# A change to a kernel

A Trainium2 kernel in Tile for eight cores. Each change is traced through the code before it is run; then its result is given, and at the end why.

## The inputs

From the reference program:

~~~python
D_MODEL = 1024
BATCH = 1
SEQ = 256
DEPTH = 2
DEC_BATCH = 1
DEC_SEQ = 1024
PAST_LEN = 256
GRID_W = 64
N_HEADS = 8
QK_NOPE = 64
QK_ROPE = 32
QK_DIM = QK_NOPE + QK_ROPE
V_HEAD = 64
Q_LORA = 384
KV_LORA = 256
CONV_CH = 512
CONV_K = 3
FNET_GROUPS = 4
N_EXPERTS = 16
EXPERT_FF = 512
CAPACITY_FACTOR = 2
ROPE_THETA = 10000.0
EPS = 1e-6
Q_BLOCK = 128
IN0_COLS = Q_LORA + KV_LORA + QK_ROPE + 3 * CONV_CH
MIX0_OUT = N_HEADS * V_HEAD + CONV_CH
kernel_name = 'hybrid_mla_shortconv_fnet_ec_diffusion_step'
~~~

The reference program's inputs, by name, type and shape, before any split over the cores:

~~~text
x_prompt: bfloat16 [1, 256, 1024]
x_sample: bfloat16 [1, 1024, 1024]
c: bfloat16 [1, 1024]
cache_c_kv_l0: bfloat16 [1, 256, 256]
cache_k_rope_l0: bfloat16 [1, 256, 32]
c_ctx: bfloat16 [1024]
norm1_l0: bfloat16 [1024]
norm2_l0: bfloat16 [1024]
w_mod_l0: bfloat16 [1024, 6144]
b_mod_l0: bfloat16 [6144]
w_in_l0: bfloat16 [1024, 2208]
q_a_norm_l0: bfloat16 [384]
w_q_up_l0: bfloat16 [384, 768]
q_norm_l0: bfloat16 [96]
kv_a_norm_l0: bfloat16 [256]
w_kv_up_l0: bfloat16 [256, 1024]
k_norm_l0: bfloat16 [96]
conv_w_l0: bfloat16 [3, 512]
w_o_l0: bfloat16 [1024, 1024]
w_router_l0: bfloat16 [1024, 16]
w_gate_l0: bfloat16 [16, 1024, 512]
w_up_l0: bfloat16 [16, 1024, 512]
w_down_l0: bfloat16 [16, 512, 1024]
norm1_l1: bfloat16 [1024]
norm2_l1: bfloat16 [1024]
w_mod_l1: bfloat16 [1024, 6144]
b_mod_l1: bfloat16 [6144]
w_f_l1: bfloat16 [1024, 1024]
w_router_l1: bfloat16 [1024, 16]
w_gate_l1: bfloat16 [16, 1024, 512]
w_up_l1: bfloat16 [16, 1024, 512]
w_down_l1: bfloat16 [16, 512, 1024]
~~~

## The kernel

This version passes the check below. Parts that the changes do not touch are left out, as marked.

~~~python
import numpy as np
import ml_dtypes
from concourse import mybir
import concourse.bass as bass
BF = mybir.dt.bfloat16
F16 = mybir.dt.float16
F32 = mybir.dt.float32
AF = mybir.ActivationFunctionType
ALU = mybir.AluOpType
AX = mybir.AxisListType.X
G8 = [list(range(8))]
EIGHT = ("core_a", "core_b", "hbm")
# ... lines 13 to 23 left out
def _tables():
    tok = np.arange(1024)
    row, col = tok // 64, tok % 64
    inv = 10000.0 ** (-np.arange(0, 16, 2, dtype=np.float32) / 16)
    ang = np.concatenate([row[:, None] * inv, col[:, None] * inv], -1).astype(np.float32)
# ... lines 29 to 35 left out
    ropek = rope[:, 64:128].copy()
# ... lines 37 to 79 left out
def kernel(tc, ins, outs):
    nc = tc.nc
    V, A, P, T, S = nc.vector, nc.scalar, nc.gpsimd, nc.tensor, nc.sync
    dump = DUMP if DUMP is not None else (lambda *a: None)
    tb = _tables()
    dr = {k: nc.inline_tensor(np.ascontiguousarray(v), name="tab_" + k) for k, v in tb.items()}
# ... lines 86 to 88 left out
        S.dma_start(out=gbuf[0 if ap.dtype == F32 else 1][0:ap.shape[0], 0:ap.shape[-1]], in_=ap)
    def coll(out, in_, repeat=None, rearrange=None):
        with tc.collective(replica_groups=G8, shared_outs=[out], sems=1) as cc:
            (r,) = cc.sems
            inc = cc.remote_dma_broadcast_einops(out, in_, remote_sem=r, repeat=repeat, rearrange=rearrange)
            cc.wait_inc(r, inc, acquire=[out])
    AG = "R p f -> S p R f"
    A2A = "R p S f -> S p R f"
    with tc.sbuf_pool(name="persist", bufs=1) as pp, tc.psum_pool(name="psum", bufs=1) as pq:
        def ps(tag, dt=F32, n=512, bufs=None):
            b = bufs or {"a": 3, "b": 3, "c": 2}[tag]
            return pq.tile([128, n], dt, name="ps_" + tag, tag=tag, bufs=b)
        f32c = pp.tile([128, 140], F32, name="f32c")
        S.dma_start(out=f32c[:], in_=dr["f32c"][:, :])
        I32, LATE, LATEP = f32c[:, 0:128], f32c[:, 128:136], f32c[:, 136:140]
        Ib = pp.tile([128, 128], BF, name="Ib")
        V.tensor_copy(Ib[:], I32)
        c16 = pp.tile([128, 384], F16, name="c16")
        P.dma_start(out=c16[:], in_=dr["c16"][:, :])
        I16, UT16, IO16 = c16[:, 0:128], c16[:, 128:256], c16[:, 256:384]
# ... lines 109 to 119 left out
        S.dma_start(out=vecA[0:8, :], in_=ins["c_ctx"][:].rearrange("(a p) -> a p", p=128))
        S.dma_start(out=vecA[8:16, :], in_=ins["c"][0, :].rearrange("(a p) -> a p", p=128))
# ... lines 122 to 126 left out
        row = 0
        vrow = {}
        def vload(name, ap, n, eng):
            nonlocal row
            eng.dma_start(out=vecr[row:row + n, :], in_=ap.rearrange("(a p) -> a p", p=128))
            vrow[name] = row
            row += n
# ... lines 134 to 154 left out
        T.transpose(vps[:, 0:16], vecA[:], Ib[0:16, 0:16])
        V.tensor_copy(vca[:], vps[:, 0:16])
        def load_vec():
# ... lines 158 to 162 left out
            T.transpose(vps[:, 0:126], vecr[0:126, :], Ib[0:126, 0:126])
            T.transpose(vps[:, 126:128], vecQ[:], Ib[0:2, 0:2])
# ... lines 165 to 169 left out
        A.activation(th[:], cview, AF.Tanh, scale=0.5)
        V.scalar_tensor_tensor(out=sil[:], in0=th[:], scalar=1.0, in1=cview, op0=ALU.add, op1=ALU.mult)
        silv = sil[:].rearrange("p (c k) -> p k c", c=2)
        V.tensor_scalar(out=cs4[:, :, 0:2], in0=silv, scalar1=0.5, scalar2=None, op0=ALU.mult)
        V.scalar_tensor_tensor(out=cs4[:, :, 2:4], in0=silv, scalar=0.5, in1=cs4[:, :, 0:2], op0=ALU.mult, op1=ALU.subtract)
# ... lines 175 to 177 left out
        def modulation(l, pool, mid=None):
            wm = pool.tile([128, 8, 768], BF, name="wm", tag="wm")
            for hh in range(4):
                S.dma_start(out=wm[:, 2 * hh:2 * hh + 2, :], in_=ins[f"w_mod_l{l}"][256 * hh:256 * hh + 256, :].rearrange("(k p) f -> p k f", p=128))
            if l == 0:
                vps = ps("c", BF, 1024)
                T.transpose(vps[:, 0:14], vecC[:], Ib[0:14, 0:14])
# ... lines 185 to 194 left out
            V.tensor_tensor(out=mt[:], in0=mt[:], in1=mpv[:, :, 2:4], op=ALU.add)
            V.tensor_tensor(out=mt[:], in0=mt[:], in1=bc(vc(f"bm{l}", 6), 2, 2), op=ALU.add)
            coll(modall[l][:], mt[:].rearrange("p i c -> p (i c)"), repeat=AG)
            m48 = modall[l][:].rearrange("p r (i c) -> p (r i) c", c=2)
            def mk(i, sc, nn):
                V.tensor_scalar(out=amod[l][i][:], in0=m48[:, 8 * sc:8 * sc + 8, :], scalar1=1.0, scalar2=None, op0=ALU.add)
# ... lines 201 to 206 left out
            return m48
        xT = [pp.tile([128, 8, 160], F32, name=f"xres{i}") for i in range(2)]
        wg = wu = wd = None
        ew = {}
        def load_gate_up(l, pool, i):
            for nm, w in (("wg", "w_gate"), ("wu", "w_up")):
                t_ = pool.tile([128, 8, 512], BF, name=f"{nm}{i}", tag=f"{nm}{i}")
                S.dma_start(out=t_[:], in_=ins[f"{w}_l{l}"][i].rearrange("(k p) f -> p k f", p=128))
                ew[nm, i] = t_
        def load_down(l, pool):
            for i in range(2):
                t_ = pool.tile([128, 4, 1024], BF, name=f"wd{i}", tag=f"wd{i}")
                S.dma_start(out=t_[:], in_=ins[f"w_down_l{l}"][i].rearrange("(k p) f -> p k f", p=128))
                ew["wd", i] = t_
        wrA = [pp.tile([128, 8, 2, 16], F32, name=f"wrA{l}") for l in (0, 1)]
        sel = pp.tile([96, 32], BF, name="sel")
        for t3 in range(3):
            V.tensor_copy(sel[32 * t3:32 * t3 + 32, :], I32[32 * t3:32 * t3 + 32, 32 * t3:32 * t3 + 32])
# ... lines 225 to 233 left out
        def moe_pre(l):
            m48 = modall[l][:].rearrange("p r (i c) -> p (r i) c", c=2)
# ... lines 236 to 238 left out
            for k in range(8):
                T.matmul(pr[0:16, 0:2], wr[l][:, k, :], m48[:, 24 + k, :], start=(k == 0), stop=(k == 7))
            dg = pp.tile([16, 2, 16], F32, name=f"dg{l}")
            V.tensor_tensor(out=dg[:], in0=bc(I32[0:16, 0:16], 1, 2), in1=bc(pr[0:16, 0:2], 2, 16), op=ALU.mult)
# ... lines 243 to 246 left out
        attn_phase(tc, nc, ins, outs, env)
# ... lines 248 to 250 left out
        ftg = tc.sbuf_pool(name="ft", bufs=1)
        env["ft"] = ftg.__enter__()
        moe_phase(tc, nc, ins, outs, 0, env)
# ... lines 254 to 257 left out
        moe_phase(tc, nc, ins, outs, 1, env)
# ... lines 259 to 262 left out
def attn_phase(tc, nc, ins, outs, env):
    e = K()
    e.__dict__.update(env)
    V, A, P, T, S = e.V, e.A, e.P, e.T, e.S
    pp, ps, coll, AG, A2A, ones, I32, Ib, dr, pid, vc, dump = (
        e.pp, e.ps, e.coll, e.AG, e.A2A, e.ones, e.I32, e.Ib, e.dr, e.pid, e.vc, e.dump)
    recv = tc.sbuf_pool(name="recv", bufs=1)
    with recv as rp:
# ... lines 271 to 291 left out
        gcs = rp.tile([128, 4, 164], F32, name="gcs")
        cu = rp.tile([128, 4, 164], F32, name="cu")
        gbs = rp.tile([128, 4, 164], F32, name="gbs")
        cs_ = rp.tile([128, 4, 130], F32, name="cs_")
# ... lines 296 to 298 left out
        def conv_tile(i, part):
# ... lines 300 to 309 left out
            A.copy(gcs[:, i], pb3[:, 0:164])
            A.copy(gbs[:, i], pb3[:, 328:492])
            V.tensor_tensor(out=cu[:, i], in0=pb3[:, 164:328], in1=gcs[:, i], op=ALU.mult)
            wv = vc("cw", 12).rearrange("p (j t) -> p j t", t=4)
            tmp = gcs[:, i]
# ... lines 315 to 319 left out
            for j in (1, 2):
                V.scalar_tensor_tensor(out=acc, in0=cp_[:, i, j:j + n], scalar=wv[:, j, i:i + 1], in1=acc, op0=ALU.mult, op1=ALU.add)
            V.tensor_tensor(out=acc, in0=acc, in1=gbs[:, i, c0_:c0_ + n], op=ALU.mult)
            for src, n, o0, c0_, hc, mc in ((cs_, 128, 32, 0, 128, 0),):
# ... lines 324 to 328 left out
                for j in (1, 2):
                    P.tensor_scalar(out=tmp[:, 0:n], in0=src[:, i, j:j + n], scalar1=wv[:, j, i:i + 1], scalar2=None, op0=ALU.mult)
                    P.tensor_tensor(out=acc, in0=acc, in1=tmp[:, 0:n], op=ALU.add)
# ... lines 332 to 334 left out
        with tc.sbuf_pool(name="pa", bufs=1) as pa:
            with tc.manual_schedule(engines={mybir.EngineType.Pool, mybir.EngineType.SP, mybir.EngineType.PE}):
# ... lines 337 to 342 left out
                def x1_transposes():
                    for kk in range(2):
                        xv = xps[kk][:].rearrange("p (k f) -> p k f", k=4)
                        for k in range(4):
                            T.transpose(xv[:, k, 0:128], X1[:, 512 * kk + 128 * k:512 * kk + 128 * k + 128], Ib[:])
                m48 = e.modulation(0, pa, x1_transposes)
# ... lines 349 to 352 left out
                dump("m48", e.modall[0][:])
# ... lines 354 to 394 left out
                A.activation(ss[:], ss[:], AF.Sqrt, bias=e.epst[:], scale=1.0 / 1024)
                V.reciprocal(ss[:], ss[:])
                D12 = pa.tile([128, 164], F32, name="D12")
                V.tensor_scalar(out=D12[:, 0:128], in0=I32, scalar1=ss[:, 0:1], scalar2=None, op0=ALU.mult)
                V.tensor_scalar(out=D12[0:36, 128:164], in0=I32[0:36, 0:36], scalar1=ss[0:36, 1:2], scalar2=None, op0=ALU.mult)
# ... lines 400 to 403 left out
                A.copy(rb[:], rbp[:, 0:164])
                hf = pa.tile([128, 8, 164], F32, name="hf", tag="t1")
                xn = pa.tile([128, 8, 164], F32, name="xn", tag="t2")
                for kk in range(2):
                    xv = xps[kk][:].rearrange("p (k f) -> p k f", k=4)
                    for k in range(4):
                        T.transpose(xv[:, k, 128:164], X2[:, 512 * kk + 128 * k:512 * kk + 128 * k + 128], Ib[0:36, 0:36])
                    ks = slice(4 * kk, 4 * kk + 4)
                    A.copy(xTb[:, ks, :], xv[:, :, 0:164])
                    V.tensor_tensor(out=xn[:, ks, :], in0=xv[:, :, 0:164], in1=bc(rb[:], 1, 4), op=ALU.mult)
                am = e.amod[0][0]
                for k in range(8):
                    for c0, n, cd in SEG:
                        if k % 2 == 0:
                            V.tensor_scalar(out=hf[:, k, c0:c0 + n], in0=xn[:, k, c0:c0 + n], scalar1=am[:, k, cd:cd + 1], scalar2=m48[:, k, cd:cd + 1], op0=ALU.mult, op1=ALU.add)
                        else:
                            A.activation(hf[:, k, c0:c0 + n], xn[:, k, c0:c0 + n], AF.Identity, scale=am[:, k, cd:cd + 1], bias=m48[:, k, cd:cd + 1])
                    if k % 2 == 0:
                        A.copy(hhi[:, k, :], hf[:, k, :])
# ... lines 423 to 444 left out
            with tc.manual_schedule(engines={mybir.EngineType.Pool, mybir.EngineType.SP}):
# ... lines 446 to 462 left out
                for i in range(3):
                    V.tensor_scalar(out=cqf[:, i], in0=cqv[:, i], scalar1=vc("qa", 3)[:, i:i + 1], scalar2=None, op0=ALU.mult)
                    A.activation(cqh[:, i], cqv[:, i], AF.Copy, scale=vc("qa", 3)[:, i:i + 1])
# ... lines 466 to 469 left out
                sp = ps("c")
                for i in range(2):
                    T.matmul(sp[:, 0:164], ones[:], sqa[:, 3 + i, :], start=(i == 0), stop=(i == 1))
                rr = pa.tile([128, 164], F32, name="rr")
                A.activation(rr[:], sp[:, 0:164], AF.Sqrt, bias=e.epst[:], scale=1.0 / 256)
# ... lines 475 to 477 left out
                A.copy(cqh[:, 3:5], cqf[:, 3:5])
# ... lines 479 to 482 left out
                A.copy(kr[:], ckv_[0:64, 2])
# ... lines 484 to 488 left out
                A.copy(kpe[64:96, :], kpp[64:96, 0:164])
                def rms_rows(sq, extra, bias, name):
# ... lines 491 to 494 left out
                    for xi, (w, x_) in enumerate(extra):
                        T.matmul(st[0:8, 0:164], w, x_, start=False, stop=(xi == len(extra) - 1))
                    rs = pa.tile([8, 164], F32, name="rs" + name)
                    A.activation(rs[:], st[0:8, 0:164], AF.Sqrt, bias=bias, scale=1.0 / 96)
# ... lines 499 to 510 left out
                for g0, g1 in ((0, 3), (3, 6), (6, 8)):
# ... lines 512 to 521 left out
                    P.tensor_tensor(out=qt[64:96, g0:g1], in0=qt[64:96, g0:g1], in1=qr[64:96, g0:g1], op=ALU.add)
                qs = pa.tile([96, 8, 328], F16, name="qs")
                for g0, g1, rv in rms_rows(sq, [(epsw[:], sqa[:, i, :]) for i in range(3)], eps2[0:8], "q"):
                    V.tensor_tensor(out=qt[0:96, g0:g1], in0=qt[0:96, g0:g1], in1=rv[0:96], op=ALU.mult)
                    A.copy(qs[:, g0:g1, 0:164], qt[0:96, g0:g1])
                    P.tensor_tensor(out=qs[:, g0:g1, 164:328], in0=qt[0:96, g0:g1], in1=qs[:, g0:g1, 0:164], op=ALU.subtract)
                coll(qin[0:96], qs[:], rearrange=A2A)
                ctp = ps("c", BF, 1024)
                for t in range(2):
                    for k in range(2):
                        T.transpose(ctp[:, 256 * k + 128 * t:256 * k + 128 * t + 128], cx[:, t, 128 * k:128 * k + 128], Ib[:])
# ... lines 533 to 535 left out
                for t in range(2):
                    T.transpose(krp[0:32, 128 * t:128 * t + 128], cx[:, t, 256:288], Ib[:])
                krc = pa.tile([32, 256], F32, name="krc")
                A.copy(krc[:], krp[0:32, 0:256])
# ... lines 540 to 543 left out
                A.copy(kcf[0:64, :], kps[0:64, 0:256])
# ... lines 545 to 550 left out
                A.activation(rkc[:], rps[0:96, 0:256], AF.Sqrt, bias=e.epst[0:96], scale=1.0 / 96)
# ... lines 552 to 561 left out
                A.copy(vctx[:, :, 0:64], vpv)
# ... lines 563 to 580 left out
                for g0, g1, rv in rms_rows(sqk, [(ones[0:32, 0:8], sqkr[:])], e.epst[0:8], "k"):
                    V.tensor_tensor(out=kt[:, g0:g1], in0=kt[:, g0:g1], in1=rv[0:96], op=ALU.mult)
                    A.copy(ks_[:, g0:g1, 0:164], kt[:, g0:g1])
                    V.tensor_tensor(out=ks_[:, g0:g1, 164:328], in0=kt[:, g0:g1], in1=ks_[:, g0:g1, 0:164], op=ALU.subtract)
                coll(kin[0:96], ks_[:], rearrange=A2A)
# ... lines 586 to 588 left out
                for dst, c0, n in ((vs, 0, 128), (vsp, 130, 32)):
# ... lines 590 to 596 left out
                    A.copy(dst[:, :, 0:64], vv)
                    V.tensor_tensor(out=dst[:, :, 64:128], in0=vv, in1=dst[:, :, 0:64], op=ALU.subtract)
                coll(vin[:, :, 0:128], vs[:], rearrange=A2A)
                coll(vpin[:], vsp[:], rearrange=A2A)
                for a_ in range(4):
                    S.dma_start(out=vpp[32 * a_:32 * a_ + 32, :, 0:128], in_=vpin[:, a_::4, :])
                tp = ps("c")
                for i in range(2):
                    T.matmul(tp[0:32, 128 * i:128 * i + 128], cqf[:, 3 + i, 130:162], I32, start=True, stop=True)
                T.matmul(tp[0:32, 256:288], kr[0:32, 130:162], I32[0:32, 0:32], start=True, stop=True)
                oc = rp.tile([32, 288], BF, name="oc")
                ocr = rp.tile([32, 8, 288], BF, name="ocr")
                A.copy(oc[:], tp[0:32, 0:288])
                coll(ocr[:], oc[:], repeat=AG)
                S.dma_start(out=outs[2][0].rearrange("(r p) f -> p r f", p=32), in_=ocr[:, :, 0:256])
                S.dma_start(out=outs[3][0].rearrange("(r p) f -> p r f", p=32), in_=ocr[:, :, 256:288])
        env["ewg"] = tc.sbuf_pool(name="ew", bufs=1, side="right")
# ... lines 614 to 617 left out
        with tc.sbuf_pool(name="pb", bufs=1) as pb:
# ... lines 619 to 641 left out
            def max_rows(blk):
                nq = 4 if blk < 2 else 2
                mp_ = ps("b")
                for i in range(nq):
                    T.matmul(mp_[0:97, 128 * i:128 * i + 128], mxp[:, 4 * blk + i, :], I32, start=True, stop=True)
# ... lines 647 to 651 left out
            def score(blk, ki):
                if ki == 0:
                    PTs[blk] = pb.tile([128, 10, 512], F16, name="PT", tag="PT", bufs=2)
                if blk < 2:
# ... lines 656 to 660 left out
                    else:
                        cs = slice(128 * (ki - 8), 128 * (ki - 8) + 128)
                        kh, kl, kh96 = kctx[0:97, 0, cs], kctx[0:96, 1, cs], kctx[0:96, 0, cs]
                else:
                    N = 256
                    qhi, qlo, qhi96 = qpr[0:97, 0, :], qpr[0:96, 1, :], qpr[0:96, 0, :]
                    cs = slice(128 * ki, 128 * ki + 128)
# ... lines 668 to 672 left out
                A.activation(PTs[blk][:, ki, 0:N], st[:, 0:N], AF.Exp, scale=SCALE)
# ... lines 674 to 695 left out
            def wo_part(ks, first, last):
                for m0 in (0, 3, 6):
                    n = min(3, 8 - m0)
                    if first:
                        wacc[m0] = ps("a")
                    wv_ = wacc[m0][:, 0:160 * n].rearrange("p (m t) -> p m t", t=160)
                    for k in ks:
                        for m in range(m0, m0 + n):
                            T.matmul(wv_[:, m - m0], wo[:, k, 128 * m:128 * m + 128], ohi[:, k, :], start=(first and k == ks[0] and m == m0), stop=False)
                            T.matmul(wv_[:, m - m0], wo[:, k, 128 * m:128 * m + 128], olo[:, k, :], start=False, stop=(last and k == ks[-1] and m == m0 + n - 1))
                    if last:
                        for m in range(m0, m0 + n):
                            for c164, nn, c160, cd in OWN:
                                V.scalar_tensor_tensor(out=e.xT[0][:, m, c160:c160 + nn], in0=wv_[:, m - m0, c160:c160 + nn], scalar=m48[:, 16 + m, cd:cd + 1],
                                                       in1=xTb[:, m, c164:c164 + nn], op0=ALU.mult, op1=ALU.add)
            e.moe_pre(0)
            with tc.manual_schedule(engines={mybir.EngineType.PE}):
# ... lines 713 to 737 left out
            coll(opin[:], osp[:], rearrange=A2A)
            coll(oin[:], osend[:], rearrange=A2A)
# ... lines 740 to 743 left out
            for k2 in range(2):
                tp = ps("b")
                tv = tp[:, 0:320].rearrange("p (k t) -> p k t", t=160)
                for q in range(2):
                    k = 2 * k2 + q
                    T.transpose(tv[:, q, 32:160], oin[:, 2 * k:2 * k + 2, :].rearrange("p a b -> p (a b)"), I32)
                    T.transpose(tv[:, q, 0:32], opin[:, 2 * k:2 * k + 2, :].rearrange("p a b -> p (a b)"), I32[0:32, 0:32])
                ks = slice(2 * k2, 2 * k2 + 2)
                A.copy(ohi[:, ks], tv)
                V.tensor_tensor(out=olo[:, ks], in0=tv, in1=ohi[:, ks], op=ALU.subtract)
            wo_part((0, 1, 2, 3), False, True)
            dump("x1", e.xT[0][:])
def finish_o(V, A, pb, o, dst, n, m):
    rc = pb.tile([128, 3], F32, name="rc", tag="rc", bufs=4)
    ot = pb.tile([128, 3, 64], F32, name="ot", tag="ot", bufs=4)
    V.reciprocal(rc[0:n, 0:m], o[:, :, 128])
    A.copy(ot[0:n, 0:m], o[:, :, 64:128])
    V.tensor_tensor(out=ot[0:n, 0:m], in0=ot[0:n, 0:m], in1=o[:, :, 0:64], op=ALU.add)
    V.tensor_tensor(out=dst, in0=ot[0:n, 0:m], in1=bc(rc[0:n, 0:m], 2, 64), op=ALU.mult)
def moe_phase(tc, nc, ins, outs, l, env):
    e = K()
    e.__dict__.update(env)
    V, A, P, T, S = e.V, e.A, e.P, e.T, e.S
    ps, coll, AG, A2A, ones, I32, I16, Ib, ones16, UT16, dump = (
        e.ps, e.coll, e.AG, e.A2A, e.ones, e.I32, e.I16, e.Ib, e.ones16, e.UT16, e.dump)
    x1, x2 = e.xT
    ew = e.ew
    m48 = e.modall[l][:].rearrange("p r (i c) -> p (r i) c", c=2)
    am = e.amod[l][1]
    with tc.sbuf_pool(name=f"moe{l}", bufs=1) as pm:
        spm = tc.manual_schedule(engines={mybir.EngineType.SP, mybir.EngineType.PE, mybir.EngineType.DVE, mybir.EngineType.Activation})
        spm.__enter__()
        if l == 0:
            cd = env["ft"].tile([128, 2, 512], F16, name="cd")
            S.dma_start(out=cd[:], in_=e.dr["cdsd"][:, :, :])
            env["ftcd"] = (cd, env["ft"].tile([128, 2, 4, 512], F16, name="shr"))
        sq = pm.tile([128, 8, 160], F32, name="sq", tag="sq")
        sqp = pm.tile([128, 3, 160], F32, name="sqp")
        x16 = pm.tile([128, 8, 160], F16, name="x16", tag="x16")
        lgT = ps("c")
        st = ps("c")
        tp1, tp2 = ps("a", F16, 1024), ps("a", F16, 1024)
        for gi, (g0, g1) in enumerate(((0, 3), (3, 6), (6, 8))):
            A.activation(sq[:, g0:g1], x1[:, g0:g1], AF.Square)
            V.tensor_reduce(out=sqp[:, gi], in_=sq[:, g0:g1].rearrange("p k t -> p t k"), axis=AX, op=ALU.add)
            P.tensor_copy(x16[:, g0:g1], x1[:, g0:g1])
            for k in range(g0, g1):
                T.matmul(lgT[0:32, 0:160], e.wrA[l][:, k].rearrange("p c f -> p (c f)"), x1[:, k, :], start=(k == 0), stop=(k == 7))
        for gi in range(3):
            for cd, c0 in ((0, 0), (1, 32)):
                T.matmul(st[:, cd:cd + 1], sqp[:, gi, c0:c0 + 128], ones[:, 0:1], start=(gi == 0 and cd == 0), stop=(gi == 2 and cd == 1))
        lgs = pm.tile([32, 160], F32, name="lgs")
        V.tensor_copy(lgs[:], lgT[0:32, 0:160])
        lgp = ps("c")
        lgv = lgp[:, 0:64].rearrange("p (c f) -> p c f", c=2)
        for cd, c0 in ((0, 0), (1, 32)):
            T.matmul(lgp[:, 32 * cd:32 * cd + 32], lgs[:, c0:c0 + 128], I32[0:32, 0:32], start=True, stop=True)
        for k in range(8):
            T.transpose(tp2[0:32, 128 * k:128 * k + 128], x16[:, k, 0:32], I16)
        for k in range(8):
            T.transpose(tp1[:, 128 * k:128 * k + 128], x16[:, k, 32:160], I16)
        r = pm.tile([128, 2], F32, name="r")
        V.tensor_scalar(out=r[:], in0=st[:, 0:2], scalar1=1.0 / 1024, scalar2=EPS, op0=ALU.mult, op1=ALU.add)
        P.tensor_tensor(out=r[:], in0=r[:], in1=e.nhalf[:], op=ALU.pow)
        lt = pm.tile([128, 2, 16], F32, name="lt")
        sm = pm.tile([128, 4], F32, name="sm")
        affs = pm.tile([128, 8, 4], F32, name="affs")
        for cd in range(2):
            V.scalar_tensor_tensor(out=lt[:, cd], in0=lgv[:, cd, 16 * cd:16 * cd + 16], scalar=r[:, cd:cd + 1], in1=e.rB[l][:, 16 * cd:16 * cd + 16], op0=ALU.mult, op1=ALU.add)
        V.tensor_reduce(out=sm[:, 0:2], in_=lt[:], axis=AX, op=ALU.max, negate=True)
        V.tensor_tensor(out=lt[:], in0=lt[:], in1=bc(sm[:, 0:2], 2, 16), op=ALU.add)
        A.activation(lt[:], lt[:], AF.Exp)
        V.tensor_reduce(out=sm[:, 2:4], in_=lt[:], axis=AX, op=ALU.add)
        V.reciprocal(sm[:, 2:4], sm[:, 2:4])
        for cd in range(2):
            V.tensor_scalar(out=affs[:, :, 2 - 2 * cd:4 - 2 * cd], in0=lt[:, cd].rearrange("p (s i) -> p s i", i=2), scalar1=sm[:, 2 + cd:3 + cd], scalar2=None, op0=ALU.mult)
        affr = pm.tile([128, 8, 4], F32, name="affr")
        coll(affr[:], affs[:], rearrange=A2A)
        dump(f"affr{l}", affr[:])
        ut = pm.tile([128, 1024], F16, name="ut", tag="x16")
        up = pm.tile([32, 1024], F16, name="up", tag="up")
        V.tensor_scalar(out=up[:], in0=tp2[0:32, :], scalar1=r[0:32, 0:1], scalar2=None, op0=ALU.mult)
# ... lines 826 to 831 stand in the diff
        coll(hs[:], ut[:], repeat=AG)
        coll(hp8[:], up[:], repeat=AG)
        for a_ in range(4):
            S.dma_start(out=hp2[32 * a_:32 * a_ + 32], in_=hp8[:, a_::4, :])
        if l == 0:
            fourier_tables(tc, nc, ins, env, hp2[:, 0, 0:8])
        row = pm.tile([128, 2, 1024], F32, name="row", tag="row")
        rowp = pm.tile([128, 2, 256], F32, name="rowp")
        x3s = pm.tile([128, 3, 32], BF, name="x3s")
        rem = pm.tile([128, 32], F32, name="rem")
        X3 = pm.tile([96, 128], BF, name="X3")
        af = affr[:].rearrange("p s c -> p (s c)")
        V.tensor_copy(x3s[:, 0], af)
        V.tensor_tensor(out=rem[:], in0=af, in1=x3s[:, 0], op=ALU.subtract)
        V.tensor_copy(x3s[:, 1], rem[:])
        V.tensor_tensor(out=x3s[:, 2], in0=rem[:], in1=x3s[:, 1], op=ALU.subtract)
        xtp = ps("a", BF, 1024)
        T.transpose(xtp[0:96, 0:128], x3s[:].rearrange("p a b -> p (a b)"), Ib[:])
        V.tensor_copy(X3[:], xtp[0:96, 0:128])
        def rows(i):
            for hh in range(2):
                rp = ps("a")
                for jj in range(4):
                    q = 4 * (4 * hh + jj) + i
                    T.matmul(rp[:, 128 * jj:128 * jj + 128], e.sel[:, q:q + 1].broadcast_to([96, 128]), X3[:], start=True, stop=True)
                A.copy(row[:, i, 512 * hh:512 * hh + 512], rp[:])
        if l == 0:
            frow = fourier_rows(tc, nc, env, pm)
        rows(0)
        rpp = ps("a")
        for i in range(2):
            for j in range(8):
                T.matmul(rpp[:, 256 * i + 32 * j:256 * i + 32 * j + 32], e.sel[:, 4 * j + 2 + i:4 * j + 3 + i].broadcast_to([96, 128]), X3[:, 0:32], start=True, stop=True)
        A.copy(rowp[:].rearrange("p i f -> p (i f)"), rpp[:])
        rows(1)
        cpp = ps("c")
        for q in range(2):
            for i in range(2):
                T.matmul(cpp[:, 2 * q + i:2 * q + i + 1], rowp[0:1, i, 128 * q:128 * q + 128], ones[0:1, 0:1], start=True, stop=True)
        colp = pm.tile([128, 4], F32, name="colp")
        chl = pm.tile([128, 4, 2], BF, name="chl")
        ahl = x3s[:, 0:2].rearrange("p h (s c) -> p s c h", c=4)
        rk = ps("c")
        Sm = pm.tile([128, 2, 8, 128], F16, name="Sm", tag="Sm")
        Smp = pm.tile([128, 2, 2, 32], F16, name="Smp")
        SmT = pm.tile([128, 2, 1024], F16, name="SmT", tag="SmT")
        SmTp = pm.tile([64, 256], F16, name="SmTp")
        xe = pm.tile([128, 8, 2, 160], F16, name="xe", tag="xe")
        gcs = pm.tile([128, 3], F32, name="gcs")
        gc = ps("c")
        rs = pm.tile([128, 2, 16], F32, name="rs")
        rsp = pm.tile([128, 2, 4], F32, name="rsp")
        rnk = pm.tile([128, 20], F32, name="rnk")
        V.memset(rs[:], 0.0)
        V.memset(rsp[:, :, 3:4], 0.0)
        def rank_block(G, r_, a, j, nb, acc):
            b0, b1 = 128 * j, 128 * j + 128
            if nb == 8 and j < 3:
# ... lines 890 to 892 left out
                A.activation(jk[:, b0:128 * nb], G[:, b0:128 * nb], AF.Copy, accum_out=acc[:, j:j + 1])
                return
            V.scalar_tensor_tensor(out=G[:, b0:b1], in0=r_[:, b0:b1], scalar=a, in1=UT16, op0=ALU.is_le, op1=ALU.mult, accum_out=acc[:, j:j + 1])
            if j < nb - 1:
                V.tensor_scalar(out=G[:, b1:128 * nb], in0=r_[:, b1:128 * nb], scalar1=a, scalar2=0.0, op0=ALU.is_le, op1=ALU.add, accum_out=acc[:, nb + j:nb + j + 1])
        Gj = {}
        def rank_cmp(i, j):
            Gj[i, j] = Off(pm.tile([128, 1024 - 128 * j], F16, name="Gs", tag=f"G{j}"), 128 * j)
            rank_block(Gj[i, j], row[:, i], affr[:, j, i:i + 1], j, 8, rs[:, i])
# ... lines 902 to 904 left out
        def rank_sum(dst, col, acc, late, nb):
            sa = pm.tile([128, 8], F32, name="sa", tag="sa", bufs=2)
            V.tensor_tensor(out=sa[:, 0:nb], in0=late, in1=acc[:, 0:nb], op=ALU.subtract)
            V.tensor_tensor(out=sa[:, 0:nb], in0=sa[:, 0:nb], in1=acc[:, nb:2 * nb], op=ALU.subtract)
            V.tensor_tensor(out=dst, in0=sa[:, 0:nb], in1=col, op=ALU.add)
# ... lines 910 to 916 left out
        def rank_prompt():
            for i in range(2):
                Gp = pm.tile([128, 2, 256], F16, name="Gp", tag="Gp", bufs=2)
# ... lines 920 to 923 left out
        def rank_prompt_fin():
            for i in range(2):
                o = slice(16 + 2 * i, 18 + 2 * i)
# ... lines 927 to 932 left out
        def gather_half(i, kk, on_act):
            gp = ps("a")
            for k4 in range(4):
                k = 4 * kk + k4
                for j in range(8):
                    T.matmul(gp[:, 128 * k4:128 * k4 + 128], hs[:, j, 128 * k:128 * k + 128], Sm[:, i, j], start=(j == 0), stop=(j == 7))
            for k4 in range(4):
                k = 4 * kk + k4
                if on_act:
                    A.activation(xe[:, k, i, 32:160], gp[:, 128 * k4:128 * k4 + 128], AF.Identity, scale=am[:, k, 1:2], bias=m48[:, 24 + k, 1:2])
                else:
                    V.tensor_scalar(out=xe[:, k, i, 32:160], in0=gp[:, 128 * k4:128 * k4 + 128], scalar1=am[:, k, 1:2], scalar2=m48[:, 24 + k, 1:2], op0=ALU.mult, op1=ALU.add)
# ... lines 945 to 951 left out
        def prompt_out():
            for k in range(8):
                o = xe[:, k, :, 0:32]
                src = gp2[k // 4][:, 64 * k:64 * k + 64].rearrange("p (i s) -> p i s", i=2)
                if k < 4:
                    A.activation(o, src, AF.Identity, scale=am[:, k, 0:1], bias=m48[:, 24 + k, 0:1])
                else:
                    V.tensor_scalar(out=o, in0=src, scalar1=am[:, k, 0:1], scalar2=m48[:, 24 + k, 0:1], op0=ALU.mult, op1=ALU.add)
        hid = pm.tile([128, 2, 4, 160], F16, name="hid")
        def gate_up(i, ms):
            for m in ms:
                gp = ps("b")
                for w, o in ((ew["wg", i], 0), (ew["wu", i], 160)):
                    for k in range(8):
                        T.matmul(gp[:, o:o + 160], w[:, k, 128 * m:128 * m + 128], xe[:, k, i, :], start=(k == 0), stop=(k == 7))
                tt = pm.tile([128, 160], F32, name="tt", tag="tt", bufs=2)
                t2 = pm.tile([128, 160], F32, name="t2", tag="t2m", bufs=2)
                A.activation(tt[:], gp[:, 0:160], AF.Tanh, scale=0.5)
                V.scalar_tensor_tensor(out=t2[:], in0=tt[:], scalar=1.0, in1=gp[:, 0:160], op0=ALU.add, op1=ALU.mult)
                V.scalar_tensor_tensor(out=hid[:, i, m], in0=t2[:], scalar=0.5, in1=gp[:, 160:320], op0=ALU.mult, op1=ALU.mult)
        def sm_transpose(i):
            tp = ps("a", F16, 1024)
            for j in range(8):
                T.transpose(tp[:, 128 * j:128 * j + 128], Sm[:, i, j], I16)
            A.copy(SmT[:, i], tp[:])
        spm.__exit__(None, None, None)
        with tc.manual_schedule(engines={mybir.EngineType.PE, mybir.EngineType.DVE, mybir.EngineType.SP}):
# ... lines 979 to 981 left out
                if l == 0 and 0 < j < 5:
                    frow(j - 1)
            V.tensor_copy(colp[:], cpp[:, 0:4])
            rank_fin(0)
            gather_half(0, 0, True)
            rank_prompt()
            gather_half(0, 1, True)
            rank_cmp(1, 0)
            rank_cmp(1, 1)
            rank_prompt_fin()
            gather_prompt()
            V.tensor_copy(chl[:, :, 0], colp[:])
            V.tensor_tensor(out=chl[:, :, 1], in0=colp[:], in1=chl[:, :, 0], op=ALU.subtract)
            rank_cmp(1, 2)
            prompt_out()
            gate_col_prompt()
            gate_col(0)
            for j in range(3):
                rank_mm(1, j)
            rank_cmp(1, 3)
            rank_cmp(1, 4)
            gate_up(0, (0,))
            for j in range(5, 8):
                rank_cmp(1, j)
            rank_mm(1, 3)
            rank_mm(1, 4)
            gate_up(0, (1,))
            for j in range(5, 8):
                rank_mm(1, j)
            rank_fin(1)
            gate_up(0, (2, 3))
            gather_half(1, 0, True)
            gather_half(1, 1, False)
            gate_col(1)
            sm_transpose(0)
            gate_up(1, range(4))
            sm_transpose(1)
        spm = tc.manual_schedule(engines={mybir.EngineType.SP})
        spm.__enter__()
        if l == 0:
            for i in range(2):
                e.load_gate_up(1, env["ewp"], i)
        V.tensor_reduce(out=gcs[:, 0:2], in_=gc[:, 0:4].rearrange("p (i h) -> p i h", h=2), axis=AX, op=ALU.add)
        for i in range(2):
            V.tensor_reduce(out=gcs[32 * i:32 * i + 32, 2:3], in_=gc[32 * i:32 * i + 32, 4 + 2 * i:6 + 2 * i], axis=AX, op=ALU.add)
        tp = ps("a", F16, 1024)
        for q in range(2):
            T.transpose(tp[0:64, 128 * q:128 * q + 128], Smp[:, q].rearrange("p i s -> p (i s)"), I16)
        V.tensor_copy(SmTp[:], tp[0:64, 0:256])
        if l == 1:
            g2row = pm.tile([128, 1024], F32, name="g2row", tag="sq")
            for hh in range(2):
                gp = ps("b")
                for mm in range(4):
                    T.matmul(gp[:, 128 * mm:128 * mm + 128], m48[:, 40 + 4 * hh + mm, 1:2].broadcast_to([128, 128]), I32, start=True, stop=True)
# ... lines 1037 to 1043 stand in the diff
                for m in range(4):
                    T.matmul(dp[:], hid[:, i, m, 32:160], ew["wd", i][:, m, cs_], start=(m == 0), stop=(m == 3))
                if l == 1:
                    V.scalar_tensor_tensor(out=ye[:, i, cs_], in0=dp[:], scalar=gcs[:, i:i + 1], in1=g2row[:, cs_], op0=ALU.mult, op1=ALU.mult)
                elif i:
                    A.activation(ye[:, i, cs_], dp[:], AF.Copy, scale=gcs[:, i:i + 1])
                else:
                    V.tensor_scalar(out=ye[:, i, cs_], in0=dp[:], scalar1=gcs[:, i:i + 1], scalar2=None, op0=ALU.mult)
            dp = ps("b")
            for i in range(2):
                for m in range(4):
                    T.matmul(dp[32 * i:32 * i + 32, :], hid[:, i, m, 0:32], ew["wd", i][:, m, cs_], start=(m == 0), stop=(m == 3))
            A.activation(yep[:, cs_], dp[0:64, :], AF.Copy, scale=gcs[0:64, 2:3])
        def evac(n, out, src, scale):
            if n % 2:
                if scale is None:
                    A.copy(out, src)
                else:
                    A.activation(out, src, AF.Copy, scale=scale)
            else:
                if scale is None:
                    V.tensor_copy(out, src)
                else:
                    V.tensor_scalar(out=out, in0=src, scalar1=scale, scalar2=None, op0=ALU.mult)
        if l == 0:
# ... lines 1069 to 1074 stand in the diff
                    ks = slice(128 * k, 128 * k + 128)
                    for hh in range(2):
                        op_ = ps("a")
                        for i in range(2):
                            T.matmul(op_[:], ye[:, i, ks], SmT[:, i, 512 * hh:512 * hh + 512], start=(i == 0), stop=(i == 1))
                        evac(hh, snd[:, 4 * hh:4 * hh + 4, kk, 32:160], op_[:].rearrange("p (a b) -> p a b", a=4), m48[:, 40 + k, 1:2])
                    op_ = ps("b")
                    T.matmul(op_[:, 0:256], yep[:, ks], SmTp[:], start=True, stop=True)
                    evac(kk, snd[:, :, kk, 0:32], op_[:, 0:256].rearrange("p (a b) -> p a b", a=8), m48[:, 40 + k, 0:1])
                coll(rcv[:, c], snd.rearrange("p s k t -> p s (k t)"), rearrange=A2A)
            def rcv_sum(c):
                sp = ps("b")
                for j in range(8):
                    T.matmul(sp[:, 0:320], I16, rcv[:, c, j, :], start=(j == 0), stop=(j == 7))
                V.tensor_tensor(out=x2[:, 2 * c:2 * c + 2, :], in0=sp[:, 0:320].rearrange("p (k t) -> p k t", k=2), in1=x1[:, 2 * c:2 * c + 2, :], op=ALU.add)
            spm.__exit__(None, None, None)
            fourier_phase(tc, nc, ins, outs, env, pm, rcv_sum)
# ... lines 1092 to 1139 stand in the diff
    sh16 = ft.tile([128, 8, 2], F16, name="sh16")
    m48 = env["modall"][1][:].rearrange("p r (i c) -> p (r i) c", c=2)
    nc.vector.tensor_copy(sh16[:], m48[:, 0:8, :])
    srow = pm.tile([2, 4, 512], F16, name="srow", tag="SmT")
    def frow(g):
        dp = ps("b")
        for k in range(2):
            T.matmul(dp[0:2, :], sh16[:, 2 * g + k, :], cd[:, k, :], start=(k == 0), stop=(k == 1))
        nc.scalar.copy(srow[:, g], dp[0:2, :])
        if g == 3:
            drow = nc.dram_tensor("shift_rows", (2, 2048), F16)
            nc.sync.dma_start(out=drow[:, :], in_=srow[:].rearrange("c g f -> c (g f)"))
            for cdd, n in ((1, 128), (0, 32)):
                nc.sync.dma_start(out=shr[0:n, cdd].rearrange("p g f -> p (g f)"), in_=drow[cdd:cdd + 1, :].broadcast_to([n, 2048]))
    return frow
def fourier_tables(tc, nc, ins, env, gap):
    S, dr, ft = nc.sync, env["dr"], env["ft"]
    env["gate"](gap)
    cst = ft.tile([128, 2, 2, 4, 512], F16, name="cst")
    for q in range(2):
        S.dma_start(out=cst[:, q], in_=dr["cs"][:, q])
    wf = ft.tile([128, 8, 1024], BF, name="wf")
    S.dma_start(out=wf[:], in_=ins["w_f_l1"][:, :].rearrange("(k p) f -> p k f", p=128))
    env["ftt"] = (cst, wf)
def fourier_phase(tc, nc, ins, outs, env, pf, rcv_sum):
    e = K()
    e.__dict__.update(env)
    V, A, P, T, S = e.V, e.A, e.P, e.T, e.S
    ps, coll, A2A, dr, dump = e.ps, e.coll, e.A2A, e.dr, e.dump
    x3, x2 = e.xT
    cst, wf = env["ftt"]
    cd, shr = env["ftcd"]
    m48 = e.modall[1][:].rearrange("p r (i c) -> p (r i) c", c=2)
    am = e.amod[1][0]
    if True:
        cpt = e.ewp.tile([32, 2, 8, 256], F16, name="cpt", tag="wd0")
        S.dma_start(out=cpt[:], in_=dr["cp"][:, :, :, :])
        sq = pf.tile([128, 8, 160], F32, name="sqF", tag="sq")
        sqs = pf.tile([128, 4, 160], F32, name="sqsF", tag="xe")
        xa = pf.tile([128, 8, 160], F16, name="xaF", tag="x16")
        st = ps("c")
        snd = pf.tile([128, 8, 2, 128], F16, name="sndF", tag="SmT")
        sndp = pf.tile([32, 8, 2, 128], F16, name="sndFp", tag="Sm")
        rcvb = pf.tile([128, 2, 8, 2, 128], F16, name="rcvF", tag="row")
        rcv, rcvp = rcvb[:, 0], rcvb[0:32, 1]
        r = pf.tile([128, 2], F32, name="rF")
        dps = {}
        def prep(c):
            ks = slice(2 * c, 2 * c + 2)
            rcv_sum(c)
            A.activation(sq[:, ks], x2[:, ks], AF.Square)
            for k in (2 * c, 2 * c + 1):
                A.activation(xa[:, k, 32:160], x2[:, k, 32:160], AF.Copy, scale=am[:, k, 1:2])
                V.tensor_scalar(out=xa[:, k, 0:32], in0=x2[:, k, 0:32], scalar1=am[:, k, 0:1], scalar2=None, op0=ALU.mult)
            V.tensor_tensor(out=sqs[:, c], in0=sq[:, 2 * c], in1=sq[:, 2 * c + 1], op=ALU.add)
# ... lines 1195 to 1202 left out
        def chan_out(g, cdd):
            n, dst = (128, snd) if cdd else (32, sndp)
            dv, sv = dps[g, cdd][0:n, :], shr[0:n, cdd, g]
            o = dst[:, 2 * g:2 * g + 2].rearrange("p s q f -> p (s q f)")
            if g < 2 + cdd:
                V.scalar_tensor_tensor(out=o, in0=dv, scalar=r[0:n, cdd:cdd + 1], in1=sv, op0=ALU.mult, op1=ALU.add)
            else:
                A.activation(o, dv, AF.Copy, scale=r[0:n, cdd:cdd + 1])
                P.tensor_tensor(out=o, in0=o, in1=sv, op=ALU.add)
        with tc.manual_schedule(engines={mybir.EngineType.PE, mybir.EngineType.SP}):
# ... lines 1213 to 1223 left out
            V.tensor_scalar(out=r[:], in0=st[:, 0:2], scalar1=1.0 / 1024, scalar2=EPS, op0=ALU.mult, op1=ALU.add)
# ... lines 1225 to 1232 left out
        coll(rcv.rearrange("p r q f -> p r (q f)"), snd[:].rearrange("p r q f -> p r (q f)"), rearrange=A2A)
        coll(rcvp.rearrange("p r q f -> p r (q f)"), sndp[:].rearrange("p r q f -> p r (q f)"), rearrange=A2A)
        fs = pf.tile([128, 8, 160], F16, name="fs", tag="hp8")
        fr = pf.tile([128, 8, 160], F16, name="fr", tag="xe")
        us = pf.tile([128, 2, 4, 2, 128], F16, name="usF", tag="hs")
        for par in range(2):
            V.tensor_tensor(out=us[:, par], in0=rcv[:, 0:4], in1=rcv[:, 4:8], op=ALU.subtract if par else ALU.add)
        for par in range(2):
            dp = ps("b")
            for r_ in range(4):
                for q in range(2):
                    T.matmul(dp[:], us[:, par, r_, q, :], cst[:, par, q, r_, :], start=(r_ == 0 and q == 0), stop=(r_ == 3 and q == 1))
            (A.copy if par else V.tensor_copy)(fs[:, :, 32 + par:160:2], dp[:].rearrange("p (a b) -> p a b", a=8))
        dp = ps("b")
        for r_ in range(8):
            for q in range(2):
                T.matmul(dp[:, 0:256], rcvp[:, r_, q, :], cpt[:, q, r_, :], start=(r_ == 0 and q == 0), stop=(r_ == 7 and q == 1))
        V.tensor_copy(fs[:, :, 0:32], dp[:, 0:256].rearrange("p (a b) -> p a b", a=8))
        coll(fr[:], fs[:], rearrange=A2A)
        for m in range(8):
# ... lines 1253 to 1255 left out
            for c0, n, cdd in ((32, 128, 1), (0, 32, 0)):
                V.scalar_tensor_tensor(out=x3[:, m, c0:c0 + n], in0=wp[:, c0:c0 + n], scalar=m48[:, 16 + m, cdd:cdd + 1], in1=x2[:, m, c0:c0 + n], op0=ALU.mult, op1=ALU.add)
        with tc.manual_schedule(engines={mybir.EngineType.SP}):
# ... lines 1259 to 1261 left out
~~~

## The check

Each version is built for the chip and then run in the instruction-level simulator with its race detector on. The run must end, and the outputs must be finite and agree with the reference within bounds. A version can fail by a data race, a semaphore race, a deadlock, NaN or inf, wrong values, a read of memory that it has not written, or a refusal by the build. The simulator fills memory that was never written with NaN and refuses most reads of bytes that still belong to an earlier tile. Tile gives a tile its slot at its first write; tiles of one tag take their slots in the order in which the code first writes them, while other ready work may be reordered; a deadlock over slots is found when the kernel is built. The race detector takes semaphore waits and drains, with what follows from them, as order. Queue order serves between TensorE's matmuls and transposes, except in the row-tile case below; on another engine it does not order a compute instruction's write after an earlier compute instruction's read, whatever the distance. It also counts as data races, when nothing orders them, two engines on one PSUM bank and 32-partition quadrant, reads included; two matmuls from different row tiles of one tiling mode into one bank and quadrant; and two Pool instructions in which different Q7 cores both read or both write the same 16 partitions, the cores being counted from each operand's start partition. A wait on an engine's compute instruction covers its earlier compute instructions. Most reads of SBUF or PSUM bytes last written under another tensor's name are refused, padding included.

## Change 1, to the kernel above

~~~diff
--- before.py
+++ after.py
@@ -826,6 +826,13 @@
         A.activation(ut[:], tp1[:], AF.Copy, scale=r[:, 1:2])
         if l == 0:
             e.moe_pre(1)
+        else:
+            xtm = pm.tile([128, 1024], F32, name="xtm")
+            for hh in range(2):
+                xp_ = ps("b")
+                for mm in range(4):
+                    T.matmul(xp_[:, 128 * mm:128 * mm + 128], x1[:, 4 * hh + mm, 32:160], I32, start=True, stop=True)
+                A.copy(xtm[:, 512 * hh:512 * hh + 512], xp_[:])
         hs = pm.tile([128, 8, 1024], F16, name="hs", tag="hs")
         hp8 = pm.tile([32, 8, 1024], F16, name="hp8", tag="hp8")
         hp2 = pm.tile([128, 2, 1024], F16, name="hp2")
@@ -1037,7 +1044,7 @@
                 A.copy(g2row[:, 512 * hh:512 * hh + 512], gp[:])
         ye = pm.tile([128, 2, 1024], F16, name="ye", tag="ye" if l else "row")
         yep = pm.tile([64, 1024], F16, name="yep", tag="up")
-        for hh in range(2):
+        def down(hh):
             cs_ = slice(512 * hh, 512 * hh + 512)
             for i in range(2):
                 dp = ps("b")
@@ -1069,6 +1076,8 @@
             rcv = pm.tile([128, 4, 8, 320], F16, name="rcv", tag="hs")
             snd4 = pm.tile([128, 4, 8, 2, 160], F16, name="snd4", tag="hp8")
             for c in range(4):
+                if c % 2 == 0:
+                    down(c // 2)
                 snd = snd4[:, c]
                 for kk in range(2):
                     k = 2 * c + kk
@@ -1092,48 +1101,63 @@
             dump("x2", x2[:])
         else:
             spm.__exit__(None, None, None)
-            sndp = pm.tile([128, 8, 8, 32], F16, name="sndp", tag="row")
-            rcvp = pm.tile([128, 8, 256], F16, name="rcvp")
-            for k in range(8):
-                op_ = ps("b")
-                T.matmul(op_[:, 0:256], yep[:, 128 * k:128 * k + 128], SmTp[:], start=True, stop=True)
-                evac(k, sndp[:, :, k, :], op_[:, 0:256].rearrange("p (a b) -> p a b", a=8), m48[:, 40 + k, 0:1])
-            coll(rcvp[:], sndp[:].rearrange("p s k t -> p s (k t)"), rearrange=A2A)
-            rcv = pm.tile([128, 4, 8, 256], F16, name="rcv", tag="hs")
-            for c in range(4):
-                snd = pm.tile([128, 8, 256], F16, name="snd", tag="snd", bufs=3)
+            W = (512, 512, 256)
+            OFF = (0, 4096, 8192)
+            rcv = pm.tile([128, 10240], F16, name="rcv", tag="hs")
+            rcvs = [rcv[:, OFF[i]:OFF[i] + 8 * W[i]].rearrange("p (j f) -> p j f", j=8) for i in range(3)]
+            snds = [pm.tile([128, 8, W[i]], F16, name="snd", tag=f"snd{i}") for i in range(3)]
+            def scatter(i, o, c):
                 for j2 in range(4):
                     op_ = ps("a")
                     for jj in range(2):
                         j = 2 * j2 + jj
-                        for i in range(2):
-                            T.matmul(op_[:, 256 * jj:256 * jj + 256], SmT[:, i, 128 * j:128 * j + 128], ye[:, i, 256 * c:256 * c + 256], start=(i == 0), stop=(i == 1))
-                    evac(j2, snd[:, 2 * j2:2 * j2 + 2, :], op_[:].rearrange("p (a b) -> p a b", a=2), None)
-                coll(rcv[:, c], snd[:], rearrange=A2A)
+                        for x_ in range(2):
+                            T.matmul(op_[:, 256 * jj:256 * jj + 256], SmT[:, x_, 128 * j:128 * j + 128], ye[:, x_, 256 * c:256 * c + 256], start=(x_ == 0), stop=(x_ == 1))
+                    evac(j2, snds[i][:, 2 * j2:2 * j2 + 2, o:o + 256], op_[:].rearrange("p (a b) -> p a b", a=2), None)
+            ov = outs[1][0].rearrange("(r p) f -> p r f", p=128)
+            opv = outs[0][0].rearrange("(r p) f -> p r f", p=32)
+            yts = [pm.tile([128, W[i]], BF, name="yt", tag=f"yt{i}") for i in range(3)]
+            yas = [pm.tile([128, 8, W[i]], BF, name="ya", tag=f"ya{i}") for i in range(3)]
+            def total(i, o, n, m0):
+                sp = ps("b")
+                for j in range(8):
+                    T.matmul(sp[:, 0:n], I16, rcvs[i][:, j, o:o + n], start=(j == 0), stop=(j == 7))
+                V.tensor_tensor(out=yts[i][:, o:o + n], in0=sp[:, 0:n], in1=xtm[:, 128 * m0:128 * m0 + n], op=ALU.add)
             xpb = pm.tile([128, 8, 32], BF, name="xpb")
-            ypt = pm.tile([32, 1024], BF, name="ypt")
-            sp = ps("b")
-            for j in range(8):
-                T.matmul(sp[:, 0:256], I16, rcvp[:, j, :], start=(j == 0), stop=(j == 7))
-            V.tensor_tensor(out=xpb[:], in0=sp[:, 0:256].rearrange("p (k t) -> p k t", k=8), in1=x1[:, :, 0:32], op=ALU.add)
-            tp = ps("a", BF, 1024)
-            for k in range(8):
-                T.transpose(tp[0:32, 128 * k:128 * k + 128], xpb[:, k, :], Ib[:])
-            A.copy(ypt[:], tp[0:32, :])
-            yb = pm.tile([32, 8, 1024], BF, name="yb", tag="hp8")
-            coll(yb[:], ypt[:], repeat=AG)
-            S.dma_start(out=outs[0][0].rearrange("(r p) f -> p r f", p=32), in_=yb[:])
-            for c in range(4):
+            with tc.manual_schedule(engines={mybir.EngineType.PE, mybir.EngineType.SP, mybir.EngineType.Pool}):
+                down(0)
+                scatter(0, 0, 0)
+                scatter(0, 256, 1)
+                coll(rcvs[0], snds[0][:], rearrange=A2A)
+                down(1)
+                total(0, 0, 512, 0)
+                coll(yas[0][:], yts[0][:], repeat=AG)
+                for k in range(8):
+                    op_ = ps("b")
+                    T.matmul(op_[:, 0:256], yep[:, 128 * k:128 * k + 128], SmTp[:], start=True, stop=True)
+                    evac(k, snds[1][:, :, 32 * k:32 * k + 32], op_[:, 0:256].rearrange("p (a b) -> p a b", a=8), m48[:, 40 + k, 0:1])
+                scatter(1, 256, 2)
+                coll(rcvs[1], snds[1][:], rearrange=A2A)
+                scatter(2, 0, 3)
+                coll(rcvs[2], snds[2][:], rearrange=A2A)
+                S.dma_start(out=ov[:, :, 0:512], in_=yas[0][:])
                 sp = ps("b")
-                for mm in range(2):
-                    T.matmul(sp[:, 128 * mm:128 * mm + 128], x1[:, 2 * c + mm, 32:160], I32, start=(mm == 0), stop=False)
                 for j in range(8):
-                    T.matmul(sp[:, 0:256], I16, rcv[:, c, j, :], start=False, stop=(j == 7))
-                yt = pm.tile([128, 256], BF, name="yt", tag="yt", bufs=2)
-                evac(c, yt[:], sp[:, 0:256], None)
-                ya = pm.tile([128, 8, 256], BF, name="ya", tag="ya", bufs=3)
-                coll(ya[:], yt[:], repeat=AG)
-                S.dma_start(out=outs[1][0].rearrange("(r p) f -> p r f", p=128)[:, :, 256 * c:256 * c + 256], in_=ya[:])
+                    T.matmul(sp[:, 0:256], I16, rcvs[1][:, j, 0:256], start=(j == 0), stop=(j == 7))
+                V.tensor_tensor(out=xpb[:], in0=sp[:, 0:256].rearrange("p (k t) -> p k t", k=8), in1=x1[:, :, 0:32], op=ALU.add)
+                total(1, 256, 256, 4)
+                tp = ps("a", BF, 1024)
+                for k in range(8):
+                    q, h = k // 2, k % 2
+                    T.transpose(tp[32 * q:32 * q + 32, 128 * h:128 * h + 128], xpb[:, k, :], Ib[:])
+                A.copy(yts[1][:, 0:256], tp[:, 0:256])
+                coll(yas[1][:], yts[1][:], repeat=AG)
+                total(2, 0, 256, 6)
+                coll(yas[2][:], yts[2][:], repeat=AG)
+                S.dma_start(out=ov[:, :, 512:768], in_=yas[1][:, :, 256:512])
+                for q in range(4):
+                    S.dma_start(out=opv[:, :, 256 * q:256 * q + 256], in_=yas[1][32 * q:32 * q + 32, :, 0:256])
+                S.dma_start(out=ov[:, :, 768:1024], in_=yas[2][:])
 def fourier_rows(tc, nc, env, pm):
     T, ps, ft = nc.tensor, env["ps"], env["ft"]
     cd, shr = env["ftcd"]
~~~

### Trace

1. The hunks in order.
- Hunk 1: for `l == 1`, new tile `xtm` [128,1024] F32 (own tag), two `ps("b")` banks, eight fp32 matmuls of `x1[:, k, 32:160]` with `I32`, two ACT copies.
- Hunk 2: the down-projection loop becomes `def down(hh)`; `ye`, `yep` and their tags stay.
- Hunk 3: for `l == 0`, `down(c // 2)` is called at c = 0 and 2.
- Hunk 4, the `l == 1` tail:
  - `rcv` [128,10240] F16 on tag `hs`.
  - New tags `snd0..2`, `yt0..2`, `ya0..2`; `xpb` is kept.
  - `sndp`, `rcvp`, `ypt`, `yb` and the two four-trip loops are removed.
  - The collectives become three all-to-alls and three gathers, under manual order on PE, SP and Pool.

2. Hunk 1 operands. `T.matmul(xp_[:, 128 * mm:...], x1[:, 4 * hh + mm, 32:160], I32, start=True, stop=True)` takes fp32 from SBUF, K = 128, and gives [token, feature]. With hh=0, mm=0 the columns 0:128 hold chunk 0; with hh=1, mm=3 columns 384:512 hold chunk 7. Each group starts and stops at once, so a later clearing of the bank's bits harms no open sum. `A.copy(xtm[:, 512 * hh:...])` writes all 1024 columns before any read in `total`. `x1` at layer 1 was already consumed by the logits matmuls. This closes.

3. Hunks 2 and 3. Does a layer 0 chunk read `ye` before it is made? c=0 calls `down(0)`, which writes `ye[:, :, 0:512]` and `yep[:, 0:512]`; c=0 and 1 read k = 0..3, columns 0..511. c=2 calls `down(1)`, and c=2 and 3 read 512..1023. In `down`, `i`, `m`, `dp` and `cs_` become locals; the later loops set their own. Closed by `if c % 2 == 0: down(c // 2)`.

4. Indices of the new tail. `OFF=(0,4096,8192)` with `8*W = 4096, 4096, 2048` ends at 10240, the width of `rcv`. `scatter(0,0,0)` and `scatter(0,256,1)` fill `snds[0]` columns 0:512 from `ye` 0:512, made by `down(0)`. `scatter(1,256,2)` and `scatter(2,0,3)` follow `down(1)`. The prompt loop fills `snds[1][:, :, 32k:32k+32]`, that is 0:256, from `yep` after both `down` calls. Every byte sent is written.

5. Totals. `total(0,0,512,0)` is one full bank and adds `xtm[:, 0:512]`. `total(1,256,256,4)` adds 512:768, `total(2,0,256,6)` adds 768:1024. Each `V.tensor_tensor` has one PSUM and one SBUF input, as the Trainium skill's PSUM page demands (at most one tensor input from PSUM).

6. Prompt transposes. k=0 goes to partitions 0:32, columns 0:128; k=3 to 32:64, 128:256; k=7 to 96:128, 128:256. Could the writes into one bank collide? They use four column tiles, with K = 128 in each transpose; the PSUM page lets column tiles share a bank and forbids only different row tiles. Each quadrant has 256 even, unit-step bf16 columns, so pairs stay aligned. Row 32q+t, column 128h+f is feature 256q+128h+f, and `opv[:, :, 256 * q:...]` takes exactly `yas[1][32 * q:..., :, 0:256]`. Values close.

7. Can the manual order wait on itself? PE: down(0), scatters, down(1), then `total(0)` needs all-to-all 0, whose input needs only the first two scatters. Gather 0 needs `total(0)`. All-to-alls 1 and 2 follow with inputs already computed before the later totals. SP's first store needs gather 0 only. The "b" banks are freed by ACT or DVE, which are not held in this order. Nothing depends on a later instruction. Removed collectives took their own `wait_inc` with them inside `coll`.

8. Slot sharing. `rcv` follows `hs`, whose readers (`gather_half`) are earlier; `shared_outs=[out]` is the same protection on each slice. The new tags have no earlier tenant. What remains is space, since the tail no longer borrows `row` and `hp8`.

9. Growth at layer 1, bytes per partition.
- `snd`: 8192+8192+4096 = 20480, against 3×4096 = 12288: +8192.
- `ya`: 20480 against 12288: +8192.
- `yt`: 2560 against 1024: +1536.
- `xtm`: +4096. `hs`: 20480 against 16384: +4096.
- `rcvp` −4096, `ypt` −2048.
- Net +19968, which is not small.

10. Total of `moe1` from printed tiles (small ones at 32).
- sq 5120, sqp 1920, x16 2560, lgs 640, five small 448: 10688.
- up 2048, hs 20480, hp8 16384, hp2 4096: 53696.
- row 8192, rowp 2048, x3s/rem/X3 576: 64512.
- colp/chl 64, Sm 4096, Smp 256, SmT 4096, SmTp 512, xe 5120, gcs/rs/rsp/rnk 288: 78944.
- G0..G7 9216, Gp 2048, sa 64, hid 2560, tt and t2 2560: 95392.
- xtm 4096, ye 4096, snd 20480, yt 2560, ya 20480, xpb 512: 147616.
The `ew` pool holds wg, wu, wd twice at 8192: 49152. Sum 196768.

11. Persistent tiles, printed: f32c 560, Ib 256, c16 768, xT 10240, wrA 2048, sel 64, dg 256: 14192. Sum 210960. The Trainium skill's SBUF page gives about 208 KiB usable, so about 2032 are left. Tiles used but allocated in left-out lines include `modall` (2×384), `amod` (4×64), `rB` (2×128), fp32 `ones` (512, since it meets fp32 `sqp`), `wr` (2×512, fp32 against `m48`), the transposed vectors behind `vc`, `vecA`, `vecr`, `vecC`, `vecQ` and `jk`. The first five alone are 2816, giving 213776, past about 208 KiB. Their allocation lines and dtypes are not printed, so this part is an inference.

12. Is that limit consistent with layer 0, which builds? Its `moe0` is 95392 + 4096 (hp8 grown to 20480 by `snd4`) + 32 = 99520. The `ft` pool adds 2048+8192+16384+16384+32 = 43040, and `ew` 49152, for 191712. This is 5056 less than the new layer 1, so 21280 remain there for persistent tiles and `jk`, while layer 1 leaves 16224. Layer 0 puts `cpt` in `wd0` and `ye` in `row`, as a pool short of space would. Persistent needs of about 17 to 20 KB fit the first and not the second. Lines 254 to 257, where `ft` should close, are left out; if it stays open the excess is larger.

13. Weighing. Data flow, bank use and order close; the riskiest new access, the quadrant transposes, closes by `tp[32 * q:32 * q + 32, ...]`. The remaining fault is SBUF space in `moe1`: the separate `snd`, `ya` and `xtm` tags carry the sum slightly beyond 208 KiB. It would be met at the build, before any run. The margin rests on left-out persistent tiles, so a pass remains possible. The forecast is a refusal for lack of space.

Verdict before the run: the build refuses it (chance of passing: 36 in 100).

### Result

The version was refused by the build.

~~~text
ValueError: Not enough space for pool "moe1" with 144.15625 kb per partition, max_allocated=0 in MemoryType.SB. There was 140.75 kb per partition left
Pool allocated at kernel.py:773
~~~

## Trying a fix

Steps 10 to 13 found this fault. The message's 144.15625 kb for pool "moe1" is step 10's 147616 bytes; 140.75 kb, 144128 bytes, were left. A repair must free 3488 bytes. `snds[0]`, 8192 bytes, fits the finished `row` tile's equal slot, which the removed `sndp` used.

~~~diff
--- before.py
+++ after.py
@@ -1106,5 +1106,5 @@
             rcv = pm.tile([128, 10240], F16, name="rcv", tag="hs")
             rcvs = [rcv[:, OFF[i]:OFF[i] + 8 * W[i]].rearrange("p (j f) -> p j f", j=8) for i in range(3)]
-            snds = [pm.tile([128, 8, W[i]], F16, name="snd", tag=f"snd{i}") for i in range(3)]
+            snds = [pm.tile([128, 8, W[i]], F16, name="snd", tag=("row", "snd1", "snd2")[i]) for i in range(3)]
             def scatter(i, o, c):
                 for j2 in range(4):
~~~

The pool falls by 8192 to 139424 bytes, 136.15625 kb, so 4704 bytes stay free. At layer 1 `ye` has its own tag, and the last reads of `row` are rank comparisons before the tail, so the first scatter can take the slot without a wait cycle. Both scatters write all of `snds[0]`. The main risk is a scheduling or collective fault that the refusal hid; the data flow of the tail otherwise closes. Chance of passing: 83 in 100.

The patched version passed the check.

The run confirms the build and the check; the patched version was not run on a chip. The patch cures the shortage: the pool falls by 8192 bytes, against 3488 missing. It gives up the separate `snd0` slot, so the first write of `snds[0]` must follow the last use of `row`. The pass covers the change as a whole; no run tested its hunks alone.

## Why change 1 failed

The rule is capacity: each tag of an open pool holds its largest tile, padded to 32 bytes, times its buffers, and the pool must fit in what the other open pools leave. Before the change, `moe1` was 127648 bytes: `snd` and `ya` each rotated three buffers of 4096, `sndp` borrowed `row`, and `yb` borrowed `hp8`.

On a chip. The build refuses this version, so no program exists and nothing reaches a chip.

The trace in hindsight. Step 10 decided it, since its sum is the pool's size to the byte. Step 9's growth of 19968 recounts correctly.

Step 11 has a false number: "f32c 560" takes 576 after padding to 32 bytes, so "14192" is 14208, "Sum 210960" is 210976, "2032 are left" is about 2016 and "213776" is 213792.

Steps 11 and 12 leaned on left-out allocations. With 208 KiB usable and `ew` at 49152, the message's remainder implies 19712 bytes held elsewhere. That lies inside step 12's "about 17 to 20 KB" and fits layer 0's 21280. The message also settles two doubts: by its remainder `ft` cannot still hold its 43040 bytes, and by the exact match with step 10 `jk` adds nothing to `moe1`. The data flow and order of steps 2 to 7 were not run in the refused version; the patched version ran them and passed.

To carry over. When a change adds or enlarges tiles, or replaces rotating buffers or borrowed tags with separate tags, add up the whole pool in padded bytes and set it beside what the other open pools leave; an idle slot that is large enough, as `row` here, may hold one of the new tiles.
